# Weight-staging buffers, start-up order of the first norm, and background task scheduling in the two-layer trunk

A Trainium2 kernel in Tile, reviewed for correctness before it was run.

## The reference

~~~python
import jax, jax.numpy as jnp
from jax import lax
import numpy as np
D_MODEL = 1024
BATCH = 1
SEQ = 256
DEPTH = 2
CHUNK = 64
Q_BLOCK = 128
HEAD_DIM = 64
N_HEADS_FOX = 6
N_HEADS_SB = 5
N_HEADS_DSA = 5
W_FOX = N_HEADS_FOX * HEAD_DIM
W_SB = N_HEADS_SB * HEAD_DIM
W_DSA = N_HEADS_DSA * HEAD_DIM
KV_LATENT = 128
N_IDX_HEADS = 4
IDX_DIM = 64
TOPK_MAX = 256
ROPE_THETA = 500000.0
ROPE_DIM = HEAD_DIM // 4
D_FF = 2816
N_BRANCH = 3
EPS = 1e-6
D_IN = 3 * W_FOX + N_HEADS_FOX + 3 * W_SB + W_DSA + KV_LATENT + N_IDX_HEADS * IDX_DIM + IDX_DIM + N_IDX_HEADS + N_BRANCH * D_MODEL
kernel_name = "hybrid_fox_stickbreak_dsa_macaron"
def _in_sizes():
    return [W_FOX, W_FOX, W_FOX, N_HEADS_FOX,
            W_SB, W_SB, W_SB,
            W_DSA, KV_LATENT, N_IDX_HEADS * IDX_DIM, IDX_DIM, N_IDX_HEADS,
            N_BRANCH * D_MODEL]
def _split_points():
    pts, acc = [], 0
    for s in _in_sizes()[:-1]:
        acc += s
        pts.append(acc)
    return pts
def rmsnorm(x, g):
    xf = x.astype(jnp.float32)
    y = xf * lax.rsqrt(jnp.mean(xf * xf, axis=-1, keepdims=True) + EPS)
    return (y * g.astype(jnp.float32)).astype(x.dtype)
def swiglu(h, w_gu, w_down):
    g, u = jnp.split(h @ w_gu, 2, axis=-1)
    return (jax.nn.silu(g) * u) @ w_down
def rope_tables(seq):
    pos = jnp.arange(seq, dtype=jnp.float32)
    inv = ROPE_THETA ** (-jnp.arange(0, ROPE_DIM, 2, dtype=jnp.float32) / ROPE_DIM)
    ang = pos[:, None] * inv[None, :]
    return jnp.cos(ang), jnp.sin(ang)
def partial_rope(x, cos, sin):
    half = ROPE_DIM // 2
    x1 = x[..., :half].astype(jnp.float32)
    x2 = x[..., half:ROPE_DIM].astype(jnp.float32)
    c = cos[None, :, None, :]
    s = sin[None, :, None, :]
    r1 = (x1 * c - x2 * s).astype(x.dtype)
    r2 = (x2 * c + x1 * s).astype(x.dtype)
    return jnp.concatenate([r1, r2, x[..., ROPE_DIM:]], axis=-1)
def forgetting_attention(q, k, v, f_logit):
    B, S, H, Dh = q.shape
    scale = Dh ** -0.5
    c = jnp.cumsum(jax.nn.log_sigmoid(f_logit.astype(jnp.float32)), axis=1)
    c = c.transpose(0, 2, 1)
    outs = []
    for start in range(0, S, Q_BLOCK):
        end = start + Q_BLOCK
        s = jnp.einsum('bqhd,bkhd->bhqk', q[:, start:end], k[:, :end]).astype(jnp.float32) * scale
        bias = c[:, :, start:end, None] - c[:, :, None, :end]
        t_pos = jnp.arange(start, end)
        s_pos = jnp.arange(end)
        mask = s_pos[None, :] <= t_pos[:, None]
        p = jax.nn.softmax(jnp.where(mask, s + bias, -jnp.inf), axis=-1)
        outs.append(jnp.einsum('bhqk,bkhd->bqhd', p.astype(v.dtype), v[:, :end]))
    return jnp.concatenate(outs, axis=1)
def stick_breaking_attention(q, k, v):
    B, S, H, Dh = q.shape
    scale = Dh ** -0.5
    outs = []
    for start in range(0, S, Q_BLOCK):
        end = start + Q_BLOCK
        z = jnp.einsum('bqhd,bkhd->bhqk', q[:, start:end], k[:, :end]).astype(jnp.float32) * scale
        t_pos = jnp.arange(start, end)
        s_pos = jnp.arange(end)
        mask = s_pos[None, :] < t_pos[:, None]
        log_1m = jnp.where(mask, jax.nn.log_sigmoid(-z), 0.0)
        acc = lax.cumsum(log_1m, axis=3, reverse=True) - log_1m
        a = jnp.where(mask, jnp.exp(jax.nn.log_sigmoid(z) + acc), 0.0)
        outs.append(jnp.einsum('bhqk,bkhd->bqhd', a.astype(v.dtype), v[:, :end]))
    return jnp.concatenate(outs, axis=1)
def dsa_attention(q, k, v, iq, ik, iw):
    B, S, H, Dh = q.shape
    scale = Dh ** -0.5
    chunk_id = jnp.arange(S) // CHUNK
    topk = min(TOPK_MAX, S // 4)
    outs = []
    for start in range(0, S, Q_BLOCK):
        end = start + Q_BLOCK
        kk = min(topk, end)
        q_chunk = chunk_id[start:end]
        rel = jax.nn.relu(jnp.einsum('bqhd,bkd->bqhk', iq[:, start:end], ik[:, :end]).astype(jnp.float32))
        score = jnp.einsum('bqhk,bqh->bqk', rel, iw[:, start:end].astype(jnp.float32))
        admissible = chunk_id[None, :end] <= q_chunk[:, None]
        score = jnp.where(admissible[None], score, -jnp.inf)
        _, sel = lax.top_k(score, kk)
        valid = chunk_id[sel] <= q_chunk[None, :, None]
        k_sel = jax.vmap(lambda kb, ib: kb[ib])(k[:, :end], sel)
        v_sel = jax.vmap(lambda vb, ib: vb[ib])(v[:, :end], sel)
        s = jnp.einsum('bqhd,bqkd->bqhk', q[:, start:end], k_sel).astype(jnp.float32) * scale
        p = jax.nn.softmax(jnp.where(valid[:, :, None, :], s, -jnp.inf), axis=-1)
        outs.append(jnp.einsum('bqhk,bqkd->bqhd', p.astype(v.dtype), v_sel))
    return jnp.concatenate(outs, axis=1)
def hybrid_mixer(h, w_in, b_forget, g_kv, w_kv_up, g_idx_k, w_up_fox, w_up_sb, w_up_dsa, w_out, cos, sin):
    B, S, _ = h.shape
    (q_a, k_a, v_a, f_a, q_b, k_b, v_b, q_c, c_kv, q_i, k_i, w_i, gates) = jnp.split(h @ w_in, _split_points(), axis=-1)
    heads = lambda t, n: t.reshape(B, S, n, HEAD_DIM)
    y_a = forgetting_attention(heads(q_a, N_HEADS_FOX), heads(k_a, N_HEADS_FOX), heads(v_a, N_HEADS_FOX), f_a + b_forget)
    y_b = stick_breaking_attention(heads(q_b, N_HEADS_SB), heads(k_b, N_HEADS_SB), heads(v_b, N_HEADS_SB))
    k_c, v_c = jnp.split(rmsnorm(c_kv, g_kv) @ w_kv_up, 2, axis=-1)
    q_c = partial_rope(heads(q_c, N_HEADS_DSA), cos, sin)
    k_c = partial_rope(k_c[:, :, None, :], cos, sin)[:, :, 0]
    q_i = partial_rope(q_i.reshape(B, S, N_IDX_HEADS, IDX_DIM), cos, sin)
    k_i = partial_rope(rmsnorm(k_i, g_idx_k)[:, :, None, :], cos, sin)[:, :, 0]
    y_c = dsa_attention(q_c, k_c, v_c, q_i, k_i, w_i)
    g_a, g_b, g_c = jnp.split(jax.nn.sigmoid(gates), N_BRANCH, axis=-1)
    merged = (g_a * (y_a.reshape(B, S, W_FOX) @ w_up_fox)
              + g_b * (y_b.reshape(B, S, W_SB) @ w_up_sb)
              + g_c * (y_c.reshape(B, S, W_DSA) @ w_up_dsa))
    return merged @ w_out
def setup_inputs(seed: int = 0) -> dict:
    key = jax.random.key(seed)
    ks = jax.random.split(key, 20)
    f32 = jnp.float32
    nrm = lambda k, shape, fan_in: jax.random.normal(k, shape, f32) * (fan_in ** -0.5)
    gain = lambda k, shape: 1.0 + 0.02 * jax.random.normal(k, shape, f32)
    return {
        "x": jax.random.normal(ks[0], (BATCH, SEQ, D_MODEL), f32),
        "g_ffn1": gain(ks[1], (DEPTH, D_MODEL)),
        "w_ffn1_gu": nrm(ks[2], (DEPTH, D_MODEL, 2 * D_FF), D_MODEL),
        "w_ffn1_down": nrm(ks[3], (DEPTH, D_FF, D_MODEL), D_FF),
        "g_mix": gain(ks[4], (DEPTH, D_MODEL)),
        "w_in": nrm(ks[5], (DEPTH, D_MODEL, D_IN), D_MODEL),
        "b_forget": 2.0 + 0.5 * jax.random.normal(ks[6], (DEPTH, N_HEADS_FOX), f32),
        "g_kv_latent": gain(ks[7], (DEPTH, KV_LATENT)),
        "w_kv_up": nrm(ks[8], (DEPTH, KV_LATENT, 2 * HEAD_DIM), KV_LATENT),
        "g_idx_k": gain(ks[9], (DEPTH, IDX_DIM)),
        "w_up_fox": nrm(ks[10], (DEPTH, W_FOX, D_MODEL), W_FOX),
        "w_up_sb": nrm(ks[11], (DEPTH, W_SB, D_MODEL), W_SB),
        "w_up_dsa": nrm(ks[12], (DEPTH, W_DSA, D_MODEL), W_DSA),
        "w_out": nrm(ks[13], (DEPTH, D_MODEL, D_MODEL), D_MODEL),
        "g_ffn2": gain(ks[14], (DEPTH, D_MODEL)),
        "w_ffn2_gu": nrm(ks[15], (DEPTH, D_MODEL, 2 * D_FF), D_MODEL),
        "w_ffn2_down": nrm(ks[16], (DEPTH, D_FF, D_MODEL), D_FF),
        "g_final": gain(ks[17], (D_MODEL,)),
    }
def reference(x, g_ffn1, w_ffn1_gu, w_ffn1_down, g_mix, w_in, b_forget, g_kv_latent, w_kv_up, g_idx_k,
              w_up_fox, w_up_sb, w_up_dsa, w_out, g_ffn2, w_ffn2_gu, w_ffn2_down, g_final):
    cos, sin = rope_tables(x.shape[1])
    for l in range(DEPTH):
        x = x + 0.5 * swiglu(rmsnorm(x, g_ffn1[l]), w_ffn1_gu[l], w_ffn1_down[l])
        x = x + hybrid_mixer(rmsnorm(x, g_mix[l]), w_in[l], b_forget[l], g_kv_latent[l], w_kv_up[l], g_idx_k[l],
                             w_up_fox[l], w_up_sb[l], w_up_dsa[l], w_out[l], cos, sin)
        x = x + 0.5 * swiglu(rmsnorm(x, g_ffn2[l]), w_ffn2_gu[l], w_ffn2_down[l])
    return rmsnorm(x, g_final)
_drawn_inputs = setup_inputs
def setup_inputs(seed=0):
    import zlib
    import numpy as np
    out = dict(_drawn_inputs(seed))
    spreads = {}
    factors = {'g_ffn1': 2.717, 'g_kv_latent': 7.307, 'g_idx_k': 3.103, 'g_ffn2': 4.167, 'g_final': 2.881}
    for name, (base, spread) in spreads.items():
        noise = np.random.default_rng([zlib.crc32(name.encode()), seed]).standard_normal(out[name].shape)
        drawn = base * np.exp(spread * noise) if base else spread * noise
        out[name] = __import__('jax').numpy.asarray(drawn.astype(out[name].dtype))
    for name, factor in factors.items():
        out[name] = (out[name] * factor).astype(out[name].dtype)
    return out
~~~

## The kernel before

This version passed the check below.

Parts that the change does not touch are left out, as marked.

~~~python
from contextlib import ExitStack
import numpy as np
import concourse.bass as bass
import concourse.tile as tile
from concourse import mybir
from concourse._compat import with_exitstack
from concourse.masks import make_identity
F32 = mybir.dt.float32
F32R = mybir.dt.float32r
BF16 = mybir.dt.bfloat16
F16 = mybir.dt.float16
I32 = mybir.dt.int32
AF = mybir.ActivationFunctionType
ALU = mybir.AluOpType
AX = mybir.AxisListType
PSUM = bass.MemoryType.PSUM
P = 128
D = 1024
SEQ = 256
NT = SEQ // P
DEPTH = 2
DFF = 2816
HD = 64
HA, HB, HC = 6, 5, 5
WA, WB, WC = HA * HD, HB * HD, HC * HD
NIH = 4
CHUNK = 64
TOPK = 64
ROPE = 16
THETA = 500000.0
EPS = 1e-6
SCALE = HD ** -0.5
NEG = -1.0e30
TAKEN = -3.0e38
QA, KA, VA, FA = 0, 384, 768, 1152
QB, KB, VB = 1158, 1478, 1798
QC, CKV, QI, KI, WI, GATES = 2118, 2438, 2566, 2822, 2886, 2890
PQC, PCKV, PQI, PKI, PWI, PVA, PFA, PVB, PR = 0, 320, 448, 704, 768, 772, 1156, 1162, 1482
D_IN = GATES + 3 * D
NB = P
FF_CHUNKS = [(i * 512, 512) for i in range(4)] + [(2048, 384), (2432, 384)]
IN_GROUPS = [(QI, 324), (QC, 448), (KA, 384), (QA, 384), (VA, 390), (QB, 384), (QB + 384, 256), (VB, 320)]
SW, SX, SY, SM = 8192.0, 4.0, 16.0, 16.0
MS_MIN, MS_MAX, G_MIN, G_MAX, LOW_MIN = 2.0 ** -6, 2.0 ** 10, 2.0 ** -8, 8.0, 0.5
class Guard:
    def __init__(self, nc, pool, flag, n_weights, n_others, norms):
        self.nc, self.pool, self.flag = nc, pool, flag
        self.n, self.w, self.o, self.m = n_weights, 0, n_weights, 0
        self.sums = pool.tile([P, n_weights + n_others], F32, tag="sums", name="sums")
        self.ms = pool.tile([P, norms, NT], F32, tag="gms", name="gms")
# ... lines 51 to 61 left out
    def verdict(self, ident, ones, gains, ps):
# ... lines 63 to 66 left out
        ok = self.pool.tile([P, nt + 2 * k + 2 * 48 + 1], F32, tag="gok", name="gok")
# ... lines 68 to 88 left out
        low = self.pool.tile([P, 2], F32, tag="glow", name="glow")
# ... lines 90 to 95 left out
def tile_trunk(ctx, tc, io, out):
    pool = ctx.enter_context(tc.tile_pool(name="gp", bufs=1))
    flag = pool.tile([P, 2], I32, tag="flag", name="flag")
# ... lines 99 to 103 left out
def trunk(ctx, tc, io, out, flag):
    nc = tc.nc
    wide = flag is None
    DT = F32R if wide else F16
    sw, sx, sy, sm = (1.0,) * 4 if wide else (SW, SX, SY, SM)
    cp = ctx.enter_context(tc.tile_pool(name="cp", bufs=1))
    wp = ctx.enter_context(tc.tile_pool(name="wp", bufs=1))
    sp = ctx.enter_context(tc.tile_pool(name="sp", bufs=1))
    pp = ctx.enter_context(tc.tile_pool(name="pp", bufs=1, space=PSUM))
    guard = None if wide else Guard(nc, cp, flag, 256, 80, 3 * DEPTH)
    def behind(i, *firsts):
        for f in firsts:
            tc.add_manual_dep(i.ins, f.ins.name, mybir.DependencyInfo(
# ... lines 117 to 120 left out
    def mmt(name):
        return pp.tile([P, 512], F32, tag="mm", bufs=4, name=name)
    def tpt(name):
        return pp.tile([P, 512], F32, tag="tp", bufs=2, name=name)
    def att(name):
        return pp.tile([P, 512], F32, tag="at", bufs=2, name=name)
    def t512(name, dt=F32):
        return sp.tile([P, 512], dt, tag="t512", bufs=6, name=name)
    def small(shape, name, bufs=8, tag=None):
        return sp.tile(shape, F32, tag=tag or "sm%d" % int(np.prod(shape[1:])), bufs=bufs, name=name)
    def down_chunks(dn, l):
        if dn == "w_ffn2_down" and l == DEPTH - 1:
            return [(0, 512), (512, 256), (768, 256)]
        return [(0, 512), (512, 512)]
    chunks = []
    for l in range(DEPTH):
        def add(nm, r, c, n):
            chunks.append((nm, l, r, c, n))
        def add_ffn(gu, dn):
            for c, n in FF_CHUNKS:
# ... lines 141 to 151 left out
            add("w_up_sb", WB, h * 512, 512)
            add("w_up_dsa", WC, h * 512, 512)
        for h in range(2):
            add("w_out", D, h * 512, 512)
        add_ffn("w_ffn2_gu", "w_ffn2_down")
    RAW, PIECE = 2048, 1024 if wide else 2048
    RAW_BUFS, HL_BUFS = (4, 6) if wide else (5, 6)
    raws, pieces, chunk_pieces = [], [], []
    for ci, (nm, l, r, c, n) in enumerate(chunks):
        nk = -(-r // P)
        rk = 4 if n > 256 else 8
        pk = rk // 2 if wide else rk
        cuts = [0, 1, 2, 3, 4, 6, 8] if ci == 0 else [0, 2, 4, 6, 8] if ci == 1 else list(range(0, nk, rk)) + [nk]
        lst = []
        for k0, k1 in zip(cuts, cuts[1:]):
            ks = list(range(k0, k1))
            raws.append((ci, ks))
            full = [k for k in ks if (k + 1) * P <= r]
            for i in range(0, len(full), pk):
                sub = full[i:i + pk]
                lst.append(len(pieces))
                pieces.append((len(raws) - 1, sub[0] - k0, len(sub), P, sub))
            if len(full) < len(ks):
                k = ks[-1]
                lst.append(len(pieces))
                pieces.append((len(raws) - 1, k - k0, 1, r - k * P, [k]))
        chunk_pieces.append(lst)
    raw_dma = []
    state = {"raw": 0, "piece": 0, "chunk": 0}
    raw_tiles, hl_tiles = {}, {}
    def emit_raw():
        i = state["raw"]
        ci, ks = raws[i]
        nm, l, r, c, n = chunks[ci]
        src = io[nm][l]
        t = wp.tile([P, RAW], F32, tag="raw", bufs=RAW_BUFS, name=f"raw{i}")
        t = t[:, :len(ks) * n].rearrange("p (k n) -> p k n", n=n)
        nf = sum((k + 1) * P <= r for k in ks)
        r0 = ks[0] * P
        if nf:
            d = nc.sync.dma_start(t[:, :nf, :], src[r0:r0 + nf * P, c:c + n].rearrange("(k p) n -> p k n", p=P))
        if nf < len(ks):
            for p0 in (0, HD):
                d = nc.sync.dma_start(t[p0:p0 + HD, nf, :], src[r0 + nf * P:r, c:c + n])
        raw_tiles[i] = t
        raw_dma.append(d)
        state["raw"] += 1
    def plain(v):
        return v.bitcast(F32) if wide else v
    def split(hv, lv, src, scale, note):
        a = nc.scalar.activation(hv, src, AF.Copy, scale=scale)
        more = {} if note is None else {"accum_out": note}
        return a, nc.vector.scalar_tensor_tensor(lv, src, scale, plain(hv), op0=ALU.mult, op1=ALU.subtract, **more)
    def note():
        return guard and guard.other()
    def emit_piece():
        i = state["piece"]
        ri, k0, nk, _, ks = pieces[i]
        while state["raw"] <= ri:
            emit_raw()
        n = chunks[raws[ri][0]][4]
        src = raw_tiles[ri][:, k0:k0 + nk, :]
        hi = wp.tile([P, PIECE], DT, tag="whi", bufs=HL_BUFS, name=f"whi{i}")
        lo = wp.tile([P, PIECE], DT, tag="wlo", bufs=HL_BUFS, name=f"wlo{i}")
        hv = hi[:, :nk * n].rearrange("p (k n) -> p k n", n=n)
        lv = lo[:, :nk * n].rearrange("p (k n) -> p k n", n=n)
        r = split(hv, lv, src, sw, guard and guard.weight())
        hl_tiles[i] = (hv, lv)
        state["piece"] += 1
        return r
    def advance(i):
        while state["piece"] < min(state.get("hold", len(pieces)), i + HL_BUFS):
            emit_piece()
        last = pieces[state["piece"] - 1][0]
        while state["raw"] < min(len(raws), last + RAW_BUFS):
            emit_raw()
    class Task:
        def __init__(self, gen):
            self.gen, self.done, self.steps = gen, False, 0
            tasks.append(self)
        def step(self):
            self.steps += 1
            try:
                next(self.gen)
            except StopIteration:
                self.done = True
                tasks.remove(self)
        def finish(self, steps=1 << 30):
            while not self.done and self.steps < steps:
                self.step()
    tasks = []
    def later(gen, n):
        for _ in range(n):
            yield
        yield from gen
    def background(n=2):
        for t in list(tasks[:n]):
            t.step()
    def next_chunk(nm, l, c, n):
        ci = state["chunk"]
        assert chunks[ci][0] == nm and chunks[ci][1] == l and chunks[ci][3:] == (c, n), (chunks[ci], nm, l, c, n)
        state["chunk"] += 1
        return chunk_pieces[ci]
    def project_T(nm, l, c, n, rhs, banks, ready=None):
        plist = next_chunk(nm, l, c, n)
        xh, xl = rhs
        nb = n // P
        lastk = pieces[plist[-1]][4][-1]
        first = {}
        for pi in plist:
            advance(pi)
            wh, wl = hl_tiles[pi]
            half = pieces[pi][3] == HD
            for j, k in enumerate(pieces[pi][4]):
                if ready:
                    ready(k)
                for b in range(nb):
                    o = banks[b // 2][:, b % 2 * SEQ:(b % 2 + 1) * SEQ]
                    h, w = (v[:, j, b * P:(b + 1) * P] for v in (wh, wl))
                    ops = [(h, xh), (w, xh)] if half else [(h, xh), (h, xl), (w, xh)]
                    end = k == lastk and (b % 2 == 1 or b == nb - 1)
                    for q, (u, v) in enumerate(ops):
                        m = nc.tensor.matmul(o, u, v[:, k, :], start=(k == 0 and q == 0 and b % 2 == 0),
                                             stop=(end and q == len(ops) - 1))
                        if k == 0 and b % 2:
                            behind(m, first[b // 2])
                        elif q == 0 and k == 0:
                            first[b // 2] = m
                if (j + 1) % every(n) == 0 or j + 1 == len(pieces[pi][4]):
                    state["last"] = m
                    background()
    def every(n):
        return 2 if n > 256 else 4
    def banks_of(n, nm):
        return [mmt(f"{nm}_{i}") for i in range((n // P + 1) // 2)]
    def widths(n):
        return [(i, 2 * i, min(2, n // P - 2 * i)) for i in range((n // P + 1) // 2)]
    def pair(t, w):
        return t[:, :w * SEQ].rearrange("p (j c) -> p j c", j=w)
    def project(nm, l, c, n, lhs, outs, ready=None, rowwise=False):
        plist = next_chunk(nm, l, c, n)
        xh, xl = lhs
        lastk = pieces[plist[-1]][4][-1]
        def product(pi, j, k, t):
            a = xh[:, k, t * P:(t + 1) * P]
            b = xl[:, k, t * P:(t + 1) * P]
# ... lines 298 to 302 left out
        if rowwise:
            for t in range(NT):
                for pi in plist:
                    advance(pi if t == 0 else plist[-1])
                    for j, k in enumerate(pieces[pi][4]):
                        product(pi, j, k, t)
                        if (j + 1) % every(n) == 0 or j + 1 == len(pieces[pi][4]):
                            background()
                ready(t)
            return
        for pi in plist:
            advance(pi)
            for j, k in enumerate(pieces[pi][4]):
                if ready:
                    ready(k)
                for t in range(NT):
                    product(pi, j, k, t)
                if (j + 1) % every(n) == 0 or j + 1 == len(pieces[pi][4]):
                    background()
    x = sp.tile([P, NT, D], F32, tag="y", name="x0")
    xT = cp.tile([P, D // P, SEQ], F32, tag="xT", name="xT")
    xv = io["x"][0].rearrange("(t p) d -> p t d", p=P)
    grow0 = cp.tile([16, P], F32, tag="grow0", name="grow0")
    grow1 = cp.tile([34, P], F32, tag="grow1", name="grow1")
    gT = cp.tile([P, 50], F32, tag="gT", name="gT")
    nc.scalar.dma_start(grow0, io["g_ffn1"].rearrange("l (k p) -> (l k) p", p=P))
    for t in range(NT):
        nc.sync.dma_start(x[:, t, :512], xv[:, t, :512])
    emit_raw()
    emit_raw()
    nc.sync.dma_start(x[:, :, 512:], xv[:, :, 512:])
    ident = cp.tile([P, P], F32, tag="ident", name="ident")
    make_identity(nc, ident)
    def gains(rows, c, n):
        ps = tpt(f"gps{c}")
        nc.tensor.transpose(ps[:, :n], rows, ident[:n, :n])
        m = min(n, 32)
        nc.vector.tensor_scalar(gT[:, c:c + m], ps[:, :m], sx, None, op0=ALU.mult)
        if n > m:
            nc.vector.tensor_copy(gT[:, c + m:c + n], ps[:, m:n])
    def warm_up(n, *first):
        ps = mmt("warm")
        for i in range(n):
            behind(nc.tensor.matmul(ps[:, :P], ident, ident, start=True, stop=True), *first)
    warm_up(9)
    gains(grow0, 0, 16)
    mhalf = cp.tile([P, NT], F32, tag="mhalf", name="mhalf")
    nc.gpsimd.memset(mhalf, -0.5)
    negones = cp.tile([P, P], F32, tag="negones", name="negones")
    nc.gpsimd.memset(negones, -1.0)
    ones = cp.tile([P, P], F32, tag="ones", name="ones")
    nc.gpsimd.memset(ones, 1.0)
    negur = cp.tile([P, P], F32R, tag="negur", name="negur")
    fr = cp.tile([P, NT, NB], F32, tag="fr", name="fr")
    nc.gpsimd.memset(fr, 0.0)
    identb = cp.tile([P, P], BF16, tag="identb", name="identb")
    nc.gpsimd.tensor_copy(identb, ident)
    def const(nm, shape, dt=F32):
        t = cp.tile(shape, dt, tag="c_" + nm, name="c_" + nm)
        return t, io[nm]
    late = []
    mask_a, mask_b, tri, negu, fsel, rope_c, rope_s = (
        late.append(const(nm, shape, dt)) or late[-1][0] for nm, shape, dt in (
            ("mask_a", [P, P], BF16), ("mask_b", [P, 2 * P], BF16), ("tri", [P, 2, SEQ], F32), ("negu", [P, P], F32),
            ("fsel", [NB, 17], F32), ("rope_c", [P, NT, ROPE], F32), ("rope_s", [P, NT, ROPE], F32)))
    bfor = cp.tile([P, DEPTH, HA], F32, tag="bfor", name="bfor")
    gidx = cp.tile([P, DEPTH, HD], F32, tag="gidx", name="gidx")
    wkv = cp.tile([P, DEPTH, P], F32, tag="wkv", name="wkv")
# ... lines 371 to 387 left out
    def split_r(hv, lv, src):
        a = nc.scalar.activation(hv, src, AF.Copy)
        return a, nc.vector.tensor_tensor(lv, src, hv.bitcast(F32), op=ALU.subtract)
    def square(src, acc, nm):
        return nc.scalar.activation(t512("sq" + nm)[:, :src.shape[-1]], src, AF.Square, accum_out=acc)
    class Norm:
        def __init__(self, gcol, nm):
            self.nm, self.gcol, self.rstd, self.R = nm, gcol, None, None
        def tiles(self):
            self.hi = sp.tile([P, D // P, SEQ], DT, tag="xThi", name="xThi" + self.nm)
            self.lo = sp.tile([P, D // P, SEQ], DT, tag="xTlo", name="xTlo" + self.nm)
# ... lines 399 to 403 left out
        def half(self, h):
            if h == 0:
                self.tiles()
                self.acc = sp.tile([P, 512], F32, tag="ikT", name="acc" + self.nm)
            with tc.high_priority():
                for k in range(4 * h, 4 * h + 4):
                    self.parts(k, xT[:, k, :])
            for i in range(2):
                sq = t512(f"sq{self.nm}_{h}{i}")
                nc.scalar.activation(pair(sq, 2), xT[:, 4 * h + 2 * i:4 * h + 2 * i + 2, :], AF.Square)
                if h == i == 0:
                    self.first = sq
                else:
                    nc.vector.tensor_tensor(self.acc, self.first, sq, op=ALU.add)
                    self.first = self.acc
            if h:
                self.task = Task(self.stats())
        def stats(self):
            yield
            yield
            ps = tpt("ss" + self.nm)
            for t in range(NT):
                for j in range(2):
                    m = nc.tensor.matmul(ps[:, 2 * t:2 * t + 2], self.acc[:, j * SEQ + t * P:j * SEQ + (t + 1) * P],
                                         ones[:, :2], start=(t == j == 0), stop=(t == j == 1))
                    if t + j:
                        behind(m, m0)
                    else:
                        m0 = m
            ms = self.mean_square()
# ... lines 434 to 436 left out
        def mean_square(self):
            return small([P, NT], "ms" + self.nm) if wide else guard.mean_square()
        def scales(self, ms):
            self.rstd = small([P, NT], "rstd" + self.nm, 2, "rstd")
            power(self.rstd, ms)
            if not wide:
                nc.vector.tensor_scalar(self.rstd, self.rstd, 1.0 / (sw * sx), None, op0=ALU.mult)
            dg = sp.tile([P, NT, P], F32, tag="kcT", name="dg" + self.nm)
# ... lines 445 to 448 left out
            ps = tpt("rb" + self.nm)
            nc.tensor.matmul(ps[:, :SEQ], ones, dg.rearrange("p t c -> p (t c)"), start=True, stop=True)
            R = sp.tile([P, SEQ], F32, tag="R", bufs=2, name="R" + self.nm)
            nc.scalar.copy(R, ps[:, :SEQ])
            self.R = R
        def ready(self, k):
            pass
        def need(self, rows):
            while self.R is None and (rows or self.rstd is None):
                self.task.step()
        def by_row(self, w):
            self.need(True)
            return self.R[:, None, :].to_broadcast([P, w, SEQ])
    class FirstNorm(Norm):
        def __init__(self, gcol, nm):
            super().__init__(gcol, nm)
            self.tiles()
            self.ps = {}
            self.copies, self.last = [], ()
        def block(self, k):
            q, j = k // 2, k % 2
            if j == 0:
                self.ps[q] = (tpt if q < 2 else att)(f"xp{self.nm}_{q}")
                for i in range(2):
                    for t in range(NT):
                        m = nc.tensor.transpose(self.ps[q][:, i * SEQ + t * P:i * SEQ + (t + 1) * P],
                                                x[:, t, (k + i) * P:(k + i + 1) * P], ident)
                        if q > 1:
                            behind(m, state["last"])
                if q == 1:
                    warm_up(4, m)
            r = self.parts(k, self.ps[q][:, j * SEQ:(j + 1) * SEQ])
            if j:
                self.copies.append((k, pair(self.ps[q], 2)))
            return r
        def begin(self, ks=range(4)):
            for k in ks:
                for r in (self.block(k), state["piece"] < HL_BUFS and emit_piece()):
                    for i, j in zip(r or (), self.last):
                        behind(i, j)
                    self.last = r or self.last
            if k == 3:
                state["hold"] = state["piece"]
            else:
                self.task = Task(self.stats())
        def ready(self, k):
            if k == 3 and state.pop("hold", None):
                self.begin(range(4, 8))
        def stats(self):
            self.ss = sp.tile([P, NT, 2], F32, tag="ss", name="ss" + self.nm)
            for h in range(2):
                for k, v in self.copies[2 * h:2 * h + 2]:
                    copy = behind(nc.scalar.copy(xT[:, k - 1:k + 1, :], v), self.last[0])
                yield
                for t in range(NT):
                    behind(square(x[:, t, h * 512:(h + 1) * 512], self.ss[:, t, h:h + 1], f"{self.nm}_{h}{t}"),
                           copy)
            yield
            ms = self.mean_square()
            nc.vector.tensor_tensor(ms, self.ss[:, :, 0], self.ss[:, :, 1], op=ALU.add)
            nc.vector.tensor_scalar(ms, ms, 1.0 / D, EPS, op0=ALU.mult, op1=ALU.add)
            yield from self.scales(ms)
    last_silu = {}
    def ffn(l, gu, dn, norm, nxt):
        ah = sp.tile([P, DFF // P, SEQ], DT, tag="bigA", name=f"ah{gu}{l}")
        al = sp.tile([P, DFF // P, SEQ], DT, tag="bigB", name=f"al{gu}{l}")
        done = {}
        def parts(s, c, n):
            for (i, j, w), st in zip(widths(n), s):
# ... lines 518 to 520 left out
        for c, n in FF_CHUNKS:
            nm = f"{gu}{l}_{c}"
            g = banks_of(n, "g" + nm)
            project_T(gu, l, c, n, (norm.hi, norm.lo), g, norm.ready)
            s = []
            def gate(k):
                if s or (norm.R is None and k < 4):
                    return
                for i, _, w in widths(n):
                    st = t512(f"s{i}{nm}")
                    nc.vector.tensor_tensor(pair(st, w), pair(g[i], w), norm.by_row(w), op=ALU.mult)
                    last_silu["i"] = nc.scalar.activation(st[:, :w * SEQ], st[:, :w * SEQ], AF.Silu)
                    s.append(st)
            u = banks_of(n, "u" + nm)
            project_T(gu, l, DFF + c, n, (norm.hi, norm.lo), u, gate)
            for i, _, w in widths(n):
                nc.vector.tensor_tensor(s[i][:, :w * SEQ], u[i][:, :w * SEQ], s[i][:, :w * SEQ], op=ALU.mult)
            done[c // P] = Task(parts(s, c, n))
        def ready(k):
            if k in done:
                done[k].finish()
        def add_T(b0, w, d, R):
            tmp = t512(f"dr{b0}{dn}{l}")
            nc.vector.scalar_tensor_tensor(pair(tmp, w), pair(d, w), 0.5 * sx, R, op0=ALU.mult, op1=ALU.mult)
            nc.vector.tensor_tensor(xT[:, b0:b0 + w, :], xT[:, b0:b0 + w, :], pair(tmp, w), op=ALU.add)
        if nxt is not None:
            for c, n in down_chunks(dn, l):
                d = banks_of(n, f"d{c}{dn}{l}")
                project_T(dn, l, c, n, (ah, al), d, ready)
                with tc.high_priority():
                    for i, b, w in widths(n):
                        add_T(c // P + b, w, d[i], norm.by_row(w))
                nxt.half(c // 512)
            return
        half = small([P, NT], "half", 1, "half")
# ... lines 556 to 576 left out
    def by_token():
        xn["x"] = y = sp.tile([P, NT, D], F32, tag="y", name="x1")
# ... lines 579 to 586 left out
    def finish_part(c, n):
        if c == 0:
            fin["ss"] = sp.tile([P, NT, 3], F32, tag="fss", name="fss")
            fin["ms"] = sp.tile([P, NT], F32, tag="fms", name="fms")
            fin["g"] = sp.tile([P, D], F32, tag="xThi", name="gfin")
# ... lines 592 to 616 left out
    def rope(v, nh, nm):
        c = rope_c[:, :, None, :].to_broadcast([P, NT, nh, ROPE])
        H = ROPE // 2
        s0 = rope_s[:, :, None, :H].to_broadcast([P, NT, nh, H])
        s1 = rope_s[:, :, None, H:].to_broadcast([P, NT, nh, H])
        ta, tb = (sp.tile([P, NT * HC * ROPE], F32, tag=k, name=k + nm)[:, :NT * nh * ROPE].rearrange(
# ... lines 623 to 627 left out
    SPANS, BANK = ((0, P), (P, 3 * P)), ((0, P), (SEQ, 2 * SEQ))
    def mixer(l, norm, nxt):
        L = str(l)
        both = sp.tile([P, NT * PR + 11 * SEQ], F32, tag="bigB", name="pr" + L)
        pr = both[:, :NT * PR].rearrange("p (t c) -> p t c", t=NT)
        qk = both[:, NT * PR:].rearrange("p (j c) -> p j c", j=11)
        gt = sp.tile([P, 24, SEQ], F32, tag="bigA", name="gt" + L)
        X = {}
# ... lines 636 to 659 left out
        def halves(ps, r, nm):
            T = sp.tile([P, 512], F32R, tag="qT", bufs=4, name="T" + nm)
# ... lines 662 to 665 left out
        def operands(st, mv, nm):
            T = sp.tile([P, 512], F32R, tag="qT", bufs=4, name="T" + nm)
            W = sp.tile([P, SEQ], F32R, tag="qW", bufs=4, name="W" + nm)
            M = T[:, SEQ:]
# ... lines 670 to 680 left out
        def key_halves(src, key):
# ... lines 682 to 684 left out
            K = sp.tile([P, 2, SEQ], F32R, tag=key, name=key + L)
# ... lines 686 to 709 left out
        def indexer():
            rope(pr[:, :, PQI:PQI + NIH * HD].rearrange("p t (h d) -> p t h d", h=NIH), NIH, "qi" + L)
            rk = row_norm(pr[:, :, PKI:PKI + HD], HD, "ki" + L)
            kin = sp.tile([P, NT, HD], F32, tag="kin", name="kin" + L)
# ... lines 714 to 719 left out
            M, W = key_halves(kin, "ikT")
            yield
            sc = sp.tile([P, 3 * P], F32, tag="isc", name="isc" + L)
            for j in range(2):
# ... lines 724 to 726 left out
                for h, T in zip((2 * j, 2 * j + 1), Ts):
                    s = att(f"is{h}_{l}")
                    scores(s, T, M, W, True)
                    rel = t512(f"rel{h}_{l}")
                    for t, ((a, b), (c, d)) in enumerate(zip(SPANS, BANK)):
                        nc.scalar.activation(rel[:, a:b], s[:, c:d], AF.Relu)
                        w = pr[:, t, PWI + h:PWI + h + 1]
                        if h == 0:
                            nc.vector.tensor_scalar(sc[:, a:b], rel[:, a:b], w, 0.0, op0=ALU.mult, op1=ALU.add)
                        else:
                            nc.vector.scalar_tensor_tensor(sc[:, a:b], rel[:, a:b], w, sc[:, a:b],
                                                           op0=ALU.mult, op1=ALU.add)
# ... lines 739 to 741 left out
            for i in range(TOPK // 8):
                for a, b in SPANS:
                    m8 = small([P, 8], f"m8{l}_{a}_{i}")
                    nc.vector.max(m8, sc[:, a:b])
                    nc.vector.match_replace(out=sc[:, a:b], in_to_replace=m8, in_values=sc[:, a:b], imm_value=TAKEN)
                yield
            X["pen"] = sp.tile([P, 3 * P], BF16, tag="pen", name="pen" + L)
            nc.vector.tensor_scalar(X["pen"], sc, -2.0e38, NEG, op0=ALU.is_gt, op1=ALU.mult)
        def latent():
            rope(pr[:, :, PQC:PQC + WC].rearrange("p t (h d) -> p t h d", h=HC), HC, "qc" + L)
            rc = row_norm(pr[:, :, PCKV:PCKV + P], P, "kv" + L)
            yield
            ckT = t512("ckT" + L)[:, :SEQ]
# ... lines 755 to 759 left out
            X["kvc"] = kvc = sp.tile([P, NT, 2, HD], F32, tag="kvc", name="kvc" + L)
            ps = tpt(f"kvp{l}")
            for t in range(NT):
                nc.tensor.matmul(ps[:, t * P:(t + 1) * P], ckT[:, t * P:(t + 1) * P], wkv[:, l, :],
                                 start=True, stop=True)
            for t in range(NT):
                nc.vector.tensor_scalar(kvc[:, t], ps[:, t * P:(t + 1) * P].rearrange("p (a d) -> p a d", a=2),
# ... lines 767 to 771 left out
        def forget():
# ... lines 773 to 777 left out
            act(e, e, AF.Exp, scale=-1.0)
            act(e, e, AF.Ln, bias=1.0)
            nc.vector.scalar_tensor_tensor(f, f, 0.0, e, op0=ALU.min, op1=ALU.subtract)
            for o in (0, 32):
                nc.vector.tensor_copy(fr[:, :, o:o + 18].rearrange("p t (a h) -> p t a h", a=3),
                                      f[:, :, None, :].to_broadcast([P, NT, 3, HA]))
            yield
            cps = tpt("cps" + L)
            for t in range(NT):
                nc.tensor.matmul(cps[:NB, :SEQ], fr[:, t, :], tri[:, t, :], start=(t == 0), stop=(t == NT - 1))
            c1 = sp.tile([NB, SEQ], BF16, tag="c1", name="c1" + L)
            c2 = sp.tile([NB, SEQ], BF16, tag="c2", name="c2" + L)
            c3 = sp.tile([NB, SEQ], BF16, tag="c3", name="c3" + L)
# ... lines 791 to 798 left out
            X["kb"] = sp.tile([NB, SEQ], BF16, tag="kb", name="kb" + L)
            nc.vector.tensor_scalar(X["kb"], c1, fsel[:, 3:4], fsel[:, 4:5], op0=ALU.mult, op1=ALU.add)
            X["qb"] = sp.tile([NB, HA, SEQ], BF16, tag="qb", name="qb" + L)
# ... lines 802 to 804 left out
        def values(heads, ws, order, v, b, nm):
            ps = tpt("y" + nm)
            for h, w in zip(heads, ws):
                r = (h % 2) * HD
                first = None
                for i, (ks, qs) in enumerate(order):
                    o = ps[r:r + HD, qs * P:(qs + 1) * P]
                    m = nc.tensor.matmul(o, v(h, ks), w[:, i * P:(i + 1) * P], start=(i == 0), stop=(i == 2))
# ... lines 813 to 833 left out
        def transposed(p, nm):
# ... lines 835 to 837 left out
            pT = t512("pT" + nm)
            nc.scalar.copy(pT[:, :3 * P], ps[:, :3 * P])
            return pT
        def softmax_heads(heads, ops, extra, v, b, nm):
            ps = []
            for h, (T, M, W) in zip(heads, ops):
                s = att(f"s{nm}{h}")
                extra(scores(s, T, M, W, False), s, h)
                ps.append(softmax(s, f"{nm}{h}"))
            for _ in range(3):
                yield
            pT = [transposed(p, f"{nm}{h}") for h, p in zip(heads, ps)]
            yield
            values(heads, pT, ((0, 0), (0, 1), (1, 1)), v, b, f"{nm}{heads[0]}")
        def fox_heads(heads, nm):
            t_f.finish()
            if 0 not in yT:
                new_yT(0)
            j = heads[0] // 2
            ops = [operands((j, h % 2 * HD), (3 + j, h % 2 * HD), f"{nm}{h}") for h in heads]
            for _ in range(3):
                yield
            kb, qb = X["kb"], X["qb"]
            def extra(first, s, h):
                chain(first, s[:, 0:P], qb[:, h, 0:P], kb[:, 0:P], start=False, stop=False)
                chain(first, s[:, SEQ:], qb[:, h, P:SEQ], kb, start=False, stop=False)
                chain(first, s[:, 0:P], identb, mask_a, start=False, stop=False)
                chain(first, s[:, 3 * P:], identb, mask_a, start=False, stop=True)
            yield from softmax_heads(heads, ops, extra, lambda h, t: pr[:, t, PVA + h * HD:PVA + (h + 1) * HD], 0, nm)
        def dsa_heads(heads, nm):
            for t in (t_idx, t_lat):
                t.finish()
            if 2 not in yT:
                new_yT(2)
            n = HD * len(heads)
            ps = blocks(f"q{nm}{heads[0]}", [(t, PQC + heads[0] * HD, n) for t in range(NT)])
            ops = [(halves(ps, (h % 2) * HD, f"{nm}{h}"), *X["kc"]) for h in heads]
# ... lines 875 to 877 left out
            def extra(first, s, h):
                chain(first, s[:, 0:P], identb, pen[:, 0:P], start=False, stop=False)
                chain(first, s[:, SEQ:], identb, pen[:, P:], start=False, stop=True)
            yield from softmax_heads(heads, ops, extra, lambda h, t: X["kvc"][:, t, 1, :], 2, nm)
        def stick_heads(heads, nm):
            if 1 not in yT:
                new_yT(1)
            at = lambda i: (6 + i // 2, i % 2 * HD)
# ... lines 886 to 889 left out
            for h, (T, M, W) in zip(heads, ops):
# ... lines 891 to 897 left out
                spl = t512(f"l{nm}{h}")[:, :3 * P]
                nc.vector.scalar_tensor_tensor(spl, s[:, :3 * P], 0.0, ev, op0=ALU.max, op1=ALU.add)
                nc.vector.scalar_tensor_tensor(ev, s[:, :3 * P], 0.0, ev, op0=ALU.min, op1=ALU.subtract)
                sh, sl = (sp.tile([P, 512], F32R, tag="qT", bufs=4, name=f"{k}{nm}{h}")[:, :3 * P] for k in "hl")
                split_r(sh, sl, spl)
                mid.append((ev, spl, sh, sl))
            yield
            yield
            for h, (ev, spl, sh, sl) in zip(heads, mid):
                s = att(f"c{nm}{h}")
                first = nc.tensor.matmul(s[:, 0:3 * P], negur, sh, start=True, stop=False)
                chain(first, s[:, 0:3 * P], negur, sl, start=False, stop=False)
                chain(first, s[:, 0:P], negones, spl[:, SEQ:], start=False, stop=True)
                nc.vector.tensor_tensor(ev, s[:, :3 * P], ev, op=ALU.add)
                act(ev, ev, AF.Exp)
# ... lines 913 to 915 left out
        def pairs(n):
            return [list(range(i, min(n, i + 2))) for i in range(0, n, 2)]
        yT = {}
        def new_yT(b):
            if "y" not in X:
                X["y"] = sp.tile([P, 18 * SEQ], DT, tag="y", name="y" + L).rearrange("p (b j c) -> p b j c", b=6, j=3)
            yT[b] = [X["y"][:, 2 * b + i] for i in range(2)]
        group(*IN_GROUPS[0], [(0, 324, False, PQI)])
        t_idx = Task(indexer())
        group(*IN_GROUPS[1], [(0, WC, True, PQC), (WC, P, False, PCKV)])
        t_lat = Task(latent())
        norm.need(True)
        for g, at, eighth in ((2, 3, False), (3, 0, True)):
            ps = group_T(*IN_GROUPS[g])
            for i, j, w in widths(WA):
                scaled(qk[:, at + j:at + j + w, :], pair(ps[i], w), norm.by_row(w), eighth)
        group(*IN_GROUPS[4], [(0, WA + HA, False, PVA)])
        t_f = Task(forget())
        for i, hs in enumerate(pairs(HA)):
            Task(later(fox_heads(hs, f"a{l}"), 2 * (i == 1)))
        for hs in pairs(HC):
            Task(dsa_heads(hs, f"c{l}"))
        ps = group_T(*IN_GROUPS[5])
        for t in range(NT):
            to, of = (slice(i * P, (i + 1) * P) for i in (1 - t, t))
            scaled(qk[:, 6:8, to], pair(ps[0], 2)[:, :, of], norm.by_row(2)[:, :, of], True)
            scaled(qk[:HD, 8, to], ps[1][:HD, of], norm.R[:HD, of], True)
        scaled(qk[HD:, 8, :], ps[1][HD:, :SEQ], norm.R[HD:, :], False)
        ps = group_T(*IN_GROUPS[6])
        scaled(qk[:, 9:11, :], pair(ps[0], 2), norm.by_row(2), False)
        group(*IN_GROUPS[7], [(0, WB, False, PVB)])
        for hs in pairs(HB):
            Task(stick_heads(hs, f"b{l}"))
        for i in range(6):
            ps = banks_of(512, f"gt{i}_{l}")
            project_T("w_in", l, GATES + i * 512, 512, (norm.hi, norm.lo), ps)
            for j, b, w in widths(512):
                scaled(gt[:, 4 * i + b:4 * i + b + w, :], pair(ps[j], w), norm.by_row(w), False)
        for t in list(tasks):
            t.finish()
        sig0 = None
        for h in range(2):
# ... lines 958 to 963 left out
        mT = sp.tile([P, 2, D // P, SEQ], DT, tag="bigB", name="mT" + L)
# ... lines 965 to 1026 left out
_INS = ["x", "g_ffn1", "w_ffn1_gu", "w_ffn1_down", "g_mix", "w_in", "b_forget", "g_kv_latent", "w_kv_up", "g_idx_k",
        "w_up_fox", "w_up_sb", "w_up_dsa", "w_out", "g_ffn2", "w_ffn2_gu", "w_ffn2_down", "g_final"]
def kernel(**inputs):
# ... lines 1030 to 1035 left out
    for name, a in data.items():
        arrays[f"in_{name}_dram"] = a
        io[name] = nc.dram_tensor(f"in_{name}_dram", a.shape, mybir.dt.from_np(a.dtype), kind="ExternalInput").ap()
    out = nc.dram_tensor("out_0_dram", (1, SEQ, D), F32, kind="ExternalOutput").ap()
# ... lines 1040 to 1044 left out
~~~

## The change

The change smooths the start of the kernel and the mixer's background work. The first weight chunk is staged in the idle `bigA` slot, one raw buffer is traded for one more hi/lo pair, and 64-row remainders join the piece in front of them. An early activation-table load, fewer warm-up matmuls and a fixed ScalarE order for the first norm's squares and copies shorten the head. In the mixer, the indexer, latent and forget tasks become side tasks that advance at every background call, while attention tasks start later and wait for the forget bias only when they score.

~~~diff
--- before.py
+++ after.py
@@ -154,9 +154,9 @@
         for h in range(2):
             add("w_out", D, h * 512, 512)
         add_ffn("w_ffn2_gu", "w_ffn2_down")
     RAW, PIECE = 2048, 1024 if wide else 2048
-    RAW_BUFS, HL_BUFS = (4, 6) if wide else (5, 6)
+    RAW_BUFS, HL_BUFS = (4, 6) if wide else (4, 7)
     raws, pieces, chunk_pieces = [], [], []
     for ci, (nm, l, r, c, n) in enumerate(chunks):
         nk = -(-r // P)
         rk = 4 if n > 256 else 8
@@ -165,27 +165,29 @@
         lst = []
         for k0, k1 in zip(cuts, cuts[1:]):
             ks = list(range(k0, k1))
             raws.append((ci, ks))
-            full = [k for k in ks if (k + 1) * P <= r]
-            for i in range(0, len(full), pk):
-                sub = full[i:i + pk]
+            for i in range(0, len(ks), pk):
+                sub = ks[i:i + pk]
                 lst.append(len(pieces))
-                pieces.append((len(raws) - 1, sub[0] - k0, len(sub), P, sub))
-            if len(full) < len(ks):
-                k = ks[-1]
-                lst.append(len(pieces))
-                pieces.append((len(raws) - 1, k - k0, 1, r - k * P, [k]))
+                pieces.append((len(raws) - 1, i, len(sub), r // P if r % P else None, sub))
         chunk_pieces.append(lst)
+        if ci == 0:
+            cuts0 = len(raws)
     raw_dma = []
     state = {"raw": 0, "piece": 0, "chunk": 0}
     raw_tiles, hl_tiles = {}, {}
     def emit_raw():
         i = state["raw"]
         ci, ks = raws[i]
         nm, l, r, c, n = chunks[ci]
         src = io[nm][l]
-        t = wp.tile([P, RAW], F32, tag="raw", bufs=RAW_BUFS, name=f"raw{i}")
+        if ci == 0:
+            if i == 0:
+                raw_tiles["first"] = sp.tile([P, D // P, n], F32, tag="bigA", name="raw_first")
+            t = raw_tiles["first"].rearrange("p k n -> p (k n)")[:, ks[0] * n:]
+        else:
+            t = wp.tile([P, RAW], F32, tag="raw", bufs=RAW_BUFS, name=f"raw{i}")
         t = t[:, :len(ks) * n].rearrange("p (k n) -> p k n", n=n)
         nf = sum((k + 1) * P <= r for k in ks)
         r0 = ks[0] * P
         if nf:
@@ -222,13 +224,13 @@
     def advance(i):
         while state["piece"] < min(state.get("hold", len(pieces)), i + HL_BUFS):
             emit_piece()
         last = pieces[state["piece"] - 1][0]
-        while state["raw"] < min(len(raws), last + RAW_BUFS):
+        while state["raw"] < min(len(raws), max(last, cuts0 - 1) + RAW_BUFS):
             emit_raw()
     class Task:
-        def __init__(self, gen):
-            self.gen, self.done, self.steps = gen, False, 0
+        def __init__(self, gen, side=False):
+            self.gen, self.done, self.steps, self.side = gen, False, 0, side
             tasks.append(self)
         def step(self):
             self.steps += 1
             try:
@@ -244,9 +246,9 @@
         for _ in range(n):
             yield
         yield from gen
     def background(n=2):
-        for t in list(tasks[:n]):
+        for t in [t for t in tasks if t.side] + [t for t in tasks if not t.side][:n]:
             t.step()
     def next_chunk(nm, l, c, n):
         ci = state["chunk"]
         assert chunks[ci][0] == nm and chunks[ci][1] == l and chunks[ci][3:] == (c, n), (chunks[ci], nm, l, c, n)
@@ -260,10 +262,10 @@
         first = {}
         for pi in plist:
             advance(pi)
             wh, wl = hl_tiles[pi]
-            half = pieces[pi][3] == HD
             for j, k in enumerate(pieces[pi][4]):
+                half = k == pieces[pi][3]
                 if ready:
                     ready(k)
                 for b in range(nb):
                     o = banks[b // 2][:, b % 2 * SEQ:(b % 2 + 1) * SEQ]
@@ -325,8 +327,9 @@
     grow0 = cp.tile([16, P], F32, tag="grow0", name="grow0")
     grow1 = cp.tile([34, P], F32, tag="grow1", name="grow1")
     gT = cp.tile([P, 50], F32, tag="gT", name="gT")
     nc.scalar.dma_start(grow0, io["g_ffn1"].rearrange("l (k p) -> (l k) p", p=P))
+    table0 = nc.scalar.preload_act_table_set("natural_log_exp_and_others")
     for t in range(NT):
         nc.sync.dma_start(x[:, t, :512], xv[:, t, :512])
     emit_raw()
     emit_raw()
@@ -343,9 +346,9 @@
     def warm_up(n, *first):
         ps = mmt("warm")
         for i in range(n):
             behind(nc.tensor.matmul(ps[:, :P], ident, ident, start=True, stop=True), *first)
-    warm_up(9)
+    warm_up(5)
     gains(grow0, 0, 16)
     mhalf = cp.tile([P, NT], F32, tag="mhalf", name="mhalf")
     nc.gpsimd.memset(mhalf, -0.5)
     negones = cp.tile([P, P], F32, tag="negones", name="negones")
@@ -418,10 +421,10 @@
                     self.first = self.acc
             if h:
                 self.task = Task(self.stats())
         def stats(self):
-            yield
-            yield
+            for _ in range(3):
+                yield
             ps = tpt("ss" + self.nm)
             for t in range(NT):
                 for j in range(2):
                     m = nc.tensor.matmul(ps[:, 2 * t:2 * t + 2], self.acc[:, j * SEQ + t * P:j * SEQ + (t + 1) * P],
@@ -463,9 +466,10 @@
         def __init__(self, gcol, nm):
             super().__init__(gcol, nm)
             self.tiles()
             self.ps = {}
-            self.copies, self.last = [], ()
+            self.copies, self.last = [], (table0,)
+            self.ss = sp.tile([P, NT, 2], F32, tag="ss", name="ss" + self.nm)
         def block(self, k):
             q, j = k // 2, k % 2
             if j == 0:
                 self.ps[q] = (tpt if q < 2 else att)(f"xp{self.nm}_{q}")
@@ -487,24 +491,31 @@
                     for i, j in zip(r or (), self.last):
                         behind(i, j)
                     self.last = r or self.last
             if k == 3:
+                self.squares(0)
                 state["hold"] = state["piece"]
             else:
+                self.last = self.copy(0), self.last[1]
                 self.task = Task(self.stats())
+        def squares(self, h):
+            for t in range(NT):
+                i = behind(square(x[:, t, h * 512:(h + 1) * 512], self.ss[:, t, h:h + 1], f"{self.nm}_{h}{t}"),
+                           self.last[0])
+                self.last = i, self.last[1]
+        def copy(self, h):
+            for k, v in self.copies[2 * h:2 * h + 2]:
+                i = behind(nc.scalar.copy(xT[:, k - 1:k + 1, :], v), self.last[0])
+            return i
         def ready(self, k):
             if k == 3 and state.pop("hold", None):
                 self.begin(range(4, 8))
         def stats(self):
-            self.ss = sp.tile([P, NT, 2], F32, tag="ss", name="ss" + self.nm)
-            for h in range(2):
-                for k, v in self.copies[2 * h:2 * h + 2]:
-                    copy = behind(nc.scalar.copy(xT[:, k - 1:k + 1, :], v), self.last[0])
-                yield
-                for t in range(NT):
-                    behind(square(x[:, t, h * 512:(h + 1) * 512], self.ss[:, t, h:h + 1], f"{self.nm}_{h}{t}"),
-                           copy)
-            yield
+            yield
+            with tc.high_priority():
+                self.squares(1)
+            yield
+            self.copy(1)
             ms = self.mean_square()
             nc.vector.tensor_tensor(ms, self.ss[:, :, 0], self.ss[:, :, 1], op=ALU.add)
             nc.vector.tensor_scalar(ms, ms, 1.0 / D, EPS, op0=ALU.mult, op1=ALU.add)
             yield from self.scales(ms)
@@ -523,9 +534,9 @@
             g = banks_of(n, "g" + nm)
             project_T(gu, l, c, n, (norm.hi, norm.lo), g, norm.ready)
             s = []
             def gate(k):
-                if s or (norm.R is None and k < 4):
+                if s or (norm.R is None and k < 6):
                     return
                 for i, _, w in widths(n):
                     st = t512(f"s{i}{nm}")
                     nc.vector.tensor_tensor(pair(st, w), pair(g[i], w), norm.by_row(w), op=ALU.mult)
@@ -744,8 +755,9 @@
                     m8 = small([P, 8], f"m8{l}_{a}_{i}")
                     nc.vector.max(m8, sc[:, a:b])
                     nc.vector.match_replace(out=sc[:, a:b], in_to_replace=m8, in_values=sc[:, a:b], imm_value=TAKEN)
                 yield
+                yield
             X["pen"] = sp.tile([P, 3 * P], BF16, tag="pen", name="pen" + L)
             nc.vector.tensor_scalar(X["pen"], sc, -2.0e38, NEG, op0=ALU.is_gt, op1=ALU.mult)
         def latent():
             rope(pr[:, :, PQC:PQC + WC].rearrange("p t (h d) -> p t h d", h=HC), HC, "qc" + L)
@@ -780,9 +792,10 @@
             nc.vector.scalar_tensor_tensor(f, f, 0.0, e, op0=ALU.min, op1=ALU.subtract)
             for o in (0, 32):
                 nc.vector.tensor_copy(fr[:, :, o:o + 18].rearrange("p t (a h) -> p t a h", a=3),
                                       f[:, :, None, :].to_broadcast([P, NT, 3, HA]))
-            yield
+            for _ in range(3):
+                yield
             cps = tpt("cps" + L)
             for t in range(NT):
                 nc.tensor.matmul(cps[:NB, :SEQ], fr[:, t, :], tri[:, t, :], start=(t == 0), stop=(t == NT - 1))
             c1 = sp.tile([NB, SEQ], BF16, tag="c1", name="c1" + L)
@@ -849,15 +862,15 @@
             pT = [transposed(p, f"{nm}{h}") for h, p in zip(heads, ps)]
             yield
             values(heads, pT, ((0, 0), (0, 1), (1, 1)), v, b, f"{nm}{heads[0]}")
         def fox_heads(heads, nm):
-            t_f.finish()
             if 0 not in yT:
                 new_yT(0)
             j = heads[0] // 2
             ops = [operands((j, h % 2 * HD), (3 + j, h % 2 * HD), f"{nm}{h}") for h in heads]
             for _ in range(3):
                 yield
+            t_f.finish()
             kb, qb = X["kb"], X["qb"]
             def extra(first, s, h):
                 chain(first, s[:, 0:P], qb[:, h, 0:P], kb[:, 0:P], start=False, stop=False)
                 chain(first, s[:, SEQ:], qb[:, h, P:SEQ], kb, start=False, stop=False)
@@ -920,20 +933,20 @@
             if "y" not in X:
                 X["y"] = sp.tile([P, 18 * SEQ], DT, tag="y", name="y" + L).rearrange("p (b j c) -> p b j c", b=6, j=3)
             yT[b] = [X["y"][:, 2 * b + i] for i in range(2)]
         group(*IN_GROUPS[0], [(0, 324, False, PQI)])
-        t_idx = Task(indexer())
+        t_idx = Task(indexer(), True)
         group(*IN_GROUPS[1], [(0, WC, True, PQC), (WC, P, False, PCKV)])
-        t_lat = Task(latent())
+        t_lat = Task(latent(), True)
         norm.need(True)
         for g, at, eighth in ((2, 3, False), (3, 0, True)):
             ps = group_T(*IN_GROUPS[g])
             for i, j, w in widths(WA):
                 scaled(qk[:, at + j:at + j + w, :], pair(ps[i], w), norm.by_row(w), eighth)
         group(*IN_GROUPS[4], [(0, WA + HA, False, PVA)])
-        t_f = Task(forget())
+        t_f = Task(forget(), True)
         for i, hs in enumerate(pairs(HA)):
-            Task(later(fox_heads(hs, f"a{l}"), 2 * (i == 1)))
+            Task(later(fox_heads(hs, f"a{l}"), 2 + 2 * (i == 1)))
         for hs in pairs(HC):
             Task(dsa_heads(hs, f"c{l}"))
         ps = group_T(*IN_GROUPS[5])
         for t in range(NT):
~~~

## The check

The check is the build for the chip, then a run in the instruction-level simulator with its race detector on. The run must end, and the outputs must be finite and agree with the reference within bounds. The ways it can end:

A. it passes
B. a data race: two accesses to the same memory (SBUF, PSUM or DRAM) that nothing orders, a PSUM bank conflict among them
C. a semaphore race: a wait that different increments can meet, or an increment or clear that is not ordered with a wait and can change what the wait sees
D. deadlock or hang: instructions wait on each other for ever, whether the build finds the cycle, the simulator stops, or the run times out
E. NaN or inf turns up in an output or on the way
F. wrong values: finite, but they differ from the reference by more than the check allows
G. a read of memory that was never written or still holds another tile's data, or an access out of bounds
H. the build refuses the kernel: no space, an operand or instruction that the hardware rules do not allow, or a check of the builder such as low-precision accumulation
I. the chip stops the program with an error

## The review, before the run

**Space.** In the narrow path, raw goes from 5×8 KiB to 4×8 KiB per partition, and whi plus wlo from 6×8 KiB to 7×8 KiB. Both totals are 88 KiB. `raw_first` is 8·512·4 = 16 KiB in tag `bigA`, whose slot is already sized by `gt` at 24 KiB. PSUM tags are unchanged: 4 + 2 + 2 = 8 banks, all that the Trainium skill's PSUM page gives.

**`bigA` reuse.** `raw_first` is written by the six chunk-0 DMAs, in disjoint column ranges, and read by pieces 0–5. The next owner, `ah`, is first written by `parts`, created after both the g and u projections of the first chunk. Those matmuls already need pieces 0–5, so the release has no cycle.

**Raw and piece counts.** `cuts0` is 6. The first `advance(0)` has four pieces and `hold` = 4, so raws go to max(3,5)+4 = 9. Raws 6–8 take three of four slots. Later, raws `last`..`last+3` fit four. `begin(range(4, 8))` emits pieces 4–6, filling seven hi/lo slots exactly. Piece 7 waits for piece 0, whose matmuls come earlier.

**Merged half blocks.** For 320 rows, ks = [0,1,2], nf = 2, and the third block is loaded into both partition halves. `half = k == pieces[pi][3]` gives 2 == 2 only there; multiples of 128 store None. Narrow uses one 1536-element piece; wide still splits into 2+1. The index `i` equals the old `sub[0] - k0`. Weight notes fall from about 232 to 224. The old count already left some of the 256 columns unused, so `verdict` must tolerate that.

**First norm.** Every `behind` edge that the diff writes joins two ScalarE instructions: table load, parts/splits, `squares(0)`, parts 4–7, `copy(0)`, `squares(1)`, `copy(1)`. The block-4 transposes wait only for the k = 2 matmul, which needs earlier splits, so no edge points backwards. `zip(r, (table0,))` constrains only the ScalarE half of the first split. `ss` is complete before `ms`, and `xT` is copied before `add_T` asks for R. `natural_log_exp_and_others` is a real set in the skill's ScalarE page. The edge needs the preload call to return an instruction, which is not visible here.

**Gate.** With `k < 6`, k = 6 still forces R, so `s` is filled before the u multiply.

**Task list.** A finished task stepped again would raise in `tasks.remove`. Side tasks come first in the snapshot, and only later non-side tasks call `t_f.finish()` or `t_idx.finish()`. Nothing finished is stepped again. `X["kb"]` is read after `t_f.finish()`.

**Slots under the new interleave.** About 16 background calls precede the fox tasks. The indexer should then be in its top-k loop, using `sc` and `m8` but no `qT` or `at`. Fox 0 and 1 keep their two-step stagger and use four `qT`. Fox 2 and the first dsa pair may run in lockstep: four `qT`, then four score tiles and four pT against six `t512`. Each transpose frees its source, so this drains.

**Least trusted place: two stick tasks in lockstep.** `qT` order is T0–T3, then sh/sl four times; `at` order is four z tiles, then four c tiles.
- The first task's second sh/sl need T2 and T3, freed by the second task's z matmuls. Those need only the first task's z tiles evacuated.
- The first c tile needs the third z evacuated, which takes `t512` slots five and six.
- That c tile frees the first spl; `values` for head 0 then frees its ev. This lets the fourth z drain; the second c tile can take the first one's slot once that one is evacuated.

The chain closes without a cycle, although some of these lines are not visible.

**Numerics and reads.** No arithmetic, dtype or accumulation flag changes. `acc` in `ikT` should be read before the indexer's keys, since group 0 should already need `rstd`.

Chances: A 82%, B 2%, C 1%, D 6%, E 1%, F 2%, G 2%, H 4%, I 0%.

Forecast: A.

## The result

The version passed the check. It also gave the right result on a Trainium2 chip.

## Why

The build, the simulator with its race detector, and a chip run all accepted this version. No run with a part left out is shown, so the reasons below come from the code. What a slip would have done is not run.

**The idle `bigA` slot.** `raw_first` is written by the six DMAs of chunk 0, in disjoint columns, and read by the splits of pieces 0 to 5. The next owner in code is `ah`, first written in `Task(parts(s, c, n))`. That line follows both `project_T` calls of the first column chunk. All writes and reads of `raw_first` therefore stand earlier in code than the waiter, and none of them needs `ah`. Staging a chunk there that is still being loaded after `parts` had begun would have put holder and waiter in the opposite order.

**Counts of staging slots.** The narrow path keeps 88 KiB per partition: 5·8 + 6·8 before, 4·8 + 7·8 after. With `cuts0` at 6, `max(last, cuts0 - 1) + RAW_BUFS` gives 9 at first, so raws 6 to 8 occupy three of four `raw` slots. Afterwards raws `last` to `last+3` fit four. In the narrow path each raw is now one piece, and piece i+6 takes the slot of piece i−1, whose matmuls are earlier in code.

**The 64-row remainder.** It is now the third block of a three-block piece, 1536 elements wide at most against `PIECE` 2048. The flag had to move from the piece to the block, and `half = k == pieces[pi][3]` now stands inside the loop over k. For 320 rows it compares k with 320 // 128 = 2. Only that block takes the two-product form; the DMA loop `for p0 in (0, HD)` fills both partition halves of it. Had the flag stayed on the whole piece, either the two full blocks would have lost a product or the remainder would have taken one too many. Either way the sum is not the one that the hi/lo split calls for; what the check would have said was not run.

**Order of the first norm.** The edges that the diff writes form a forward chain on ScalarE: table load, splits, `squares(0)`, later splits, `copy(0)`, `squares(1)`, `copy(1)`. The transposes for q > 1 wait for `state["last"]`, the k = 2 matmul, because `ready(3)` is called before the k = 3 matmuls. Each predecessor is earlier in code, so these edges alone make no cycle. Both columns of `ss` are written before the add into `ms`.

**The task list.** `step` removes a finished task, so stepping it again would raise in `tasks.remove`. `background` takes a snapshot with the side tasks in front. A fox or dsa task that calls `t_f.finish()` or `t.finish()` does so after those side tasks have had their turn. With the side tasks last, a side task still unfinished at that call would have been finished there and then stepped again, and the trace would have stopped. `kb, qb = X["kb"], X["qb"]` is read after `t_f.finish()`, which moved below the three yields and still stands directly before that line.

**Interleaving of attention tasks.** More lockstep changes the order in which `qT`, `at` and `t512` tiles are first written. That the build finished shows that the emitted order has no cycle over slots.

**Not settled.** The edge to `table0` needs the preload call to return an instruction; the build shows that it does. Whether the wide fallback was taken in any run is not shown. How much slack the `qT` and `t512` counts leave is not shown either.

## On a chip

Nothing printed here says whether the simulator follows which activation tables are loaded. The Trainium skill's page "ScalarE: Activation LUTs" says that a function missing from the active set does not fault but writes wrong, smooth-looking values, though the compiler back end normally puts a load before each activation that needs one; this change preloads a set by hand. Here a Trainium2 run gave the right result, which closes that question for the path that ran. The time that the change was meant to save is not shown.

## The review in hindsight

The forecast was right. What decided it was arithmetic on the changed constants: 88 KiB on both sides, nine raws at the first `advance`, seven hi/lo slots filled by pieces 4 to 6, and the weight notes falling from 232 to 224, which a count over the chunk lists confirms. The tracing of `half` to k = 2 and the point that side tasks come first in the snapshot closed the two places where a slip would have been easy.

There is one real flaw. The lockstep of the third fox task with the first dsa pair was dismissed with "Each transpose frees its source, so this drains", without placing the `t512` and `at` holders and waiters in code order as was done for the stick tasks. The result bears the conclusion out, but that step was asserted. The wide path's slot counts were hardly looked at; there six hi/lo slots take pieces 0 to 5 and `begin(range(4, 8))` stops after piece 5.

## What to carry to other kernels

When staging borrows another tile's slot, find the next owner's first write and check that every write and read of the borrowed tile stands before it in code. When pieces are merged, check that each property once held per piece is now tested per block. When background tasks are reordered, check that no task in a snapshot can be finished by one stepped before it, and count the slots of each tag again under the new order.
